# A change to a kernel

A Trainium2 kernel in Tile for eight cores. Each change is traced through the code before it is run; then its result is given, and at the end why.

## The inputs

From the reference program:

~~~python
D_MODEL = 1024
BATCH = 1
SEQ = 256
DEPTH = 2
CHUNK = 64
Q_BLOCK = 128
EPS = 1e-6
N_HEADS = 6
NOPE_DIM = 128
ROPE_DIM = 64
V_DIM = 128
Q_LORA = 384
KV_LORA = 256
ROPE_THETA = 10000.0
ATTN_WIDTH = N_HEADS * V_DIM
POOL_WINDOWS = (2, 4, 8, 16)
N_POOL_GROUPS = len(POOL_WINDOWS)
POOL_GROUP_DIM = 64
POOL_WIDTH = N_POOL_GROUPS * POOL_GROUP_DIM
MIX_WIDTH = ATTN_WIDTH + POOL_WIDTH
IN_COLS = Q_LORA + KV_LORA + ROPE_DIM + POOL_WIDTH
D_FF = 2816
N_EXPERTS = 8
TOP_K = 2
D_FF_EXPERT = 3584
N_DENSE = (DEPTH + 1) // 2
N_MOE = DEPTH // 2
kernel_name = "hybrid_mla_pool_moe_sandwich"
_drawn_inputs = setup_float32
def setup_float32(seed: int = 0) -> dict:
    key = jax.random.key(0)
    ks = iter(jax.random.split(key, 32))
    f32 = jnp.float32
    def w(shape, fan_in):
        return jax.random.normal(next(ks), shape, f32) * (fan_in ** -0.5)
    def gain(shape):
        return 1.0 + 0.05 * jax.random.normal(next(ks), shape, f32)
    return {
        "x": jax.random.normal(next(ks), (BATCH, SEQ, D_MODEL), f32),
        "attn_pre_g": gain((DEPTH, D_MODEL)),
        "attn_post_g": gain((DEPTH, D_MODEL)),
        "ffn_pre_g": gain((DEPTH, D_MODEL)),
        "ffn_post_g": gain((DEPTH, D_MODEL)),
        "w_in": w((DEPTH, D_MODEL, IN_COLS), D_MODEL),
        "q_norm_g": gain((DEPTH, Q_LORA)),
        "kv_norm_g": gain((DEPTH, KV_LORA)),
        "w_uq": w((DEPTH, Q_LORA, N_HEADS, NOPE_DIM + ROPE_DIM), Q_LORA),
        "w_ukv": w((DEPTH, KV_LORA, N_HEADS, NOPE_DIM + V_DIM), KV_LORA),
        "pool_w": w((DEPTH, N_POOL_GROUPS, POOL_GROUP_DIM, POOL_GROUP_DIM), POOL_GROUP_DIM),
        "pool_scale": gain((DEPTH, POOL_WIDTH)),
        "w_out": w((DEPTH, MIX_WIDTH, D_MODEL), MIX_WIDTH),
        "w_gate_d": w((N_DENSE, D_MODEL, D_FF), D_MODEL),
        "w_up_d": w((N_DENSE, D_MODEL, D_FF), D_MODEL),
        "w_down_d": w((N_DENSE, D_FF, D_MODEL), D_FF),
        "w_router": w((N_MOE, D_MODEL, N_EXPERTS), D_MODEL),
        "w_gate_e": w((N_MOE, N_EXPERTS, D_MODEL, D_FF_EXPERT), D_MODEL),
        "w_up_e": w((N_MOE, N_EXPERTS, D_MODEL, D_FF_EXPERT), D_MODEL),
        "w_down_e": w((N_MOE, N_EXPERTS, D_FF_EXPERT, D_MODEL), D_FF_EXPERT),
    }
def setup_float32(seed=0):
    import zlib
    import numpy as np
    out = dict(_drawn_inputs(seed))
    spreads = {}
    factors = {}
    for name, (base, spread) in spreads.items():
        noise = np.random.default_rng([zlib.crc32(name.encode()), seed]).standard_normal(out[name].shape)
        drawn = base * np.exp(spread * noise) if base else spread * noise
        out[name] = __import__('jax').numpy.asarray(drawn.astype(out[name].dtype))
    for name, factor in factors.items():
        out[name] = (out[name] * factor).astype(out[name].dtype)
    return out
def setup_inputs():
    return {k: jnp.asarray(v).astype(jnp.bfloat16) for k, v in setup_float32(0).items()}
~~~

## The kernel

This version passes the check below. Parts that the changes do not touch are left out, as marked.

~~~python
import contextlib
import numpy as np
import concourse.bass as bass
import concourse.tile as tile
from concourse import mybir
BF = mybir.dt.bfloat16
F32 = mybir.dt.float32
F16 = mybir.dt.float16
U32 = mybir.dt.uint32
AF = mybir.ActivationFunctionType
OP = mybir.AluOpType
AX = mybir.AxisListType
G8 = [list(range(8))]
C = 96
X = 128
B = dict(z0=1, a0=5, h0=1.5, f0a=0.5, f0=9.5, z1=9.5, a1=7)
W = dict(start=20, g0=9, tr=2, zo=3, z=22, sm=3, av=3, out0=8, out1=4, outf=13, sum=3, res0=4, res1=3, res2=15, h0=18, dn=3, rt=28, ps=4)
EPS = 1e-6
SCALE = 192.0 ** -0.5
NEG = -1.0e30
def input_shard_spec():
    c8 = ("core_a", "core_b", "hbm")
    return {
        "x": (None, c8, None),
        "w_out": (None, c8, None),
        "w_gate_d": (None, None, c8),
        "w_up_d": (None, None, c8),
        "w_down_d": (None, c8, None),
        "w_gate_e": (None, c8, None, None),
        "w_up_e": (None, c8, None, None),
        "w_down_e": (None, c8, None, None),
    }
def _tables():
    import ml_dtypes
    b16 = ml_dtypes.bfloat16
    p = np.arange(128)
    ident = np.eye(128, dtype=np.float32)
    z = np.zeros((128, 48), np.float32)
    z[p, 16 + p % 16] = 1.0
    tri = (p[:, None] < p[None, :]).astype(np.float32)
    cb = np.zeros((128, 624), np.float32)
    cb[:, 0:128] = ident
    cb[:, 128:176] = z
    cb[:, 176:304] = tri
    cb[0, 304:368] = 1.0
    cb[0, 432:496] = NEG
    for q in range(4):
        cb[q, 496 + 32 * q:528 + 32 * q] = 1.0
    qm = (p[:, None] % 32 == p[None, :] % 32).astype(np.float32)
    inv = 1.0 / (10000.0 ** (np.arange(0, 64, 2, dtype=np.float32) / 64.0))
    ang = np.arange(256, dtype=np.float32)[None, :] * inv.astype(np.float32)[:, None]
    cos, sin = np.cos(ang), np.sin(ang)
    cosf = np.concatenate([cos, cos], 0)
    sinf = np.concatenate([-sin, sin], 0)
    cf = np.zeros((128, 512), np.float32)
    cf[:, 0:128] = qm
    cf[0:64, 128:384] = cosf * SCALE
    cf[64:128, 128:384] = sinf * SCALE
    cf[:, 384:512] = 1 + np.arange(128)[None, :]
    pf = np.zeros((8, 128, 76), np.float32)
    pa = np.zeros((8, 128, 768), np.float32)
    t = np.arange(256)
    for c in range(8):
        for h in (0, 64):
            pf[c, h:h + 64, 0:32] = cosf[:, 32 * c:32 * c + 32]
            pf[c, h:h + 64, 32:64] = sinf[:, 32 * c:32 * c + 32]
        pf[c, :, 64] = 1.0 if c < 6 else 0.0
        pf[c, :, 65] = 1.0 if c == 6 else 0.0
        pf[c, :, 66] = 1.0 if c == 7 else 0.0
        pf[c, :, 67 + c] = 1.0
        if c >= 6:
            for half in range(2):
                win = (2, 4, 8, 16)[(c - 6) * 2 + half]
                start = np.maximum(t + 1 - win, 0)
                cnt = (t + 1 - start).astype(np.float32)
                a = ((t[None, :] >= start[:, None]) & (t[None, :] <= t[:, None])) / cnt[:, None]
                a = (a - np.eye(256)).T
# ... lines 78 to 81 left out
def kernel(tc, ins, outs):
    nc = tc.nc
    E = mybir.EngineType
    with tc.manual_schedule(engines={E.PE, E.Activation, E.DVE, E.SP}):
        _body(tc, ins, outs)
def _body(tc, ins, outs):
    nc = tc.nc
    EN = mybir.EngineType
    out = outs[0]
    cb_np, cf_np, pf_np, pa_np = _tables()
    cb_d = nc.inline_tensor(cb_np, name="tab_cb")
    cf_d = nc.inline_tensor(cf_np, name="tab_cf")
    pf_d = nc.inline_tensor(pf_np, name="tab_pf")
    pa_d = nc.inline_tensor(pa_np, name="tab_pa")
    SYNC = mybir.DependencyInfo(mybir.DependencyClass.Sync, mybir.DependencyReason.DATA)
    def after(inst, ev):
        if ev is not None:
            tc.add_manual_dep(inst.ins, ev.ins.name, SYNC, reason="pace")
        return inst
    LNEXP, SILU = "natural_log_exp_and_others", "silu_and_others"
    st = contextlib.ExitStack()
    with st:
        P = st.enter_context(tc.sbuf_pool(name="pers", bufs=1))
        GA = st.enter_context(tc.sbuf_pool(name="wa", bufs=2))
        GB = st.enter_context(tc.sbuf_pool(name="wb", bufs=4))
        PS = st.enter_context(tc.psum_pool(name="ps", bufs=8))
        def bank(dt=F32):
            return PS.tile([128, 512 if dt == F32 else 1024], dt, tag="bank", name="bank")
        def ring(pool=None):
            return (pool or GA).tile([128, 12288], BF, tag="ring", name="ring")
        ones = P.tile([128, 128], BF, name="ones")
        nc.vector.memset(ones[:], 1.0)
        epst = P.tile([128, 1], F32, name="epst")
        nc.vector.memset(epst[:], EPS)
        ln32 = P.tile([128, 1], F32, name="ln32")
        nc.vector.memset(ln32[:], float(np.log(32.0)))
        fill = P.tile([128, 256], BF, name="fill")
        nc.vector.memset(fill[:], 0.0)
        def warm(n):
            if n > 0:
                sc = bank()
                for _ in range(n):
                    nc.tensor.matmul(sc[:, 0:256], ones[:], fill[:], start=True, stop=True)
        w_in_t = {}
        def load_w_in(l, ev=None):
            t = ring()
            v = t[:].rearrange("p (k c) -> p k c", k=8)
            src = ins["w_in"][l].rearrange("(k p) c -> p k c", p=128)
            for a, b in ((384, 704), (0, 384), (704, 960)):
                after(nc.sync.dma_start(out=v[:, :, a:b], in_=src[:, :, a:b]), ev)
            w_in_t[l] = v
        def rope_columns(v, ev=None):
            for r in range(2):
                after(nc.gpsimd.tensor_copy(out=v[:, :, 960 + 64 * r:1024 + 64 * r], in_=v[:, :, 640:704]), ev)
                after(nc.gpsimd.tensor_copy(out=v[:, :, 1088 + 64 * r:1120 + 64 * r], in_=v[:, :, 672:704]), ev)
                after(nc.gpsimd.tensor_copy(out=v[:, :, 1120 + 64 * r:1152 + 64 * r], in_=v[:, :, 640:672]), ev)
        xb = P.tile([128, 256], BF, name="xb")
        cb = P.tile([128, 624], BF, name="cb")
        cf = P.tile([128, 512], F32, name="cf")
        qmat = cf[:, 0:128]
        ctab = cf[:, 128:384]
        iota = cf[:, 384:512]
        ident = cb[:, 0:128]
        gnames = ("attn_pre_g", "attn_post_g", "ffn_pre_g", "ffn_post_g")
        grow = P.tile([4, 8, 256], BF, name="grow")
        t0 = ring()
        w0 = t0[:].rearrange("p (k c) -> p k c", k=8)
        w_in_t[0] = w0
        wsrc = ins["w_in"][0].rearrange("(k p) c -> p k c", p=128)
        nc.sync.dma_start(out=w0[:, :, 384:704], in_=wsrc[:, :, 384:704])
        for q in range(4):
            (nc.scalar if q % 2 == 0 else nc.sync).dma_start(out=xb[q * 32:q * 32 + 32],
                                                             in_=ins["x"][0][:, q * 256:q * 256 + 256])
        nc.scalar.dma_start(out=cf[:, 0:128], in_=cf_d[:, 0:128])
        nc.sync.dma_start(out=cb[:], in_=cb_d[:, :])
        for i, nm in enumerate(gnames):
            nc.gpsimd.dma_start(out=grow[:, 2 * i:2 * i + 2],
                                                           in_=ins[nm].rearrange("l (q j) -> q l j", q=4))
        nc.sync.dma_start(out=w0[:, :, 0:384], in_=wsrc[:, :, 0:384])
        nc.sync.dma_start(out=w0[:, :, 704:960], in_=wsrc[:, :, 704:960])
        nc.scalar.preload_act_table_set(LNEXP)
        pid = nc.sync.partition_id()
        head = nc.sync.snap(pid % 6)
        pf = P.tile([128, 76], F32, name="pf")
        nc.sync.dma_start(out=pf[:], in_=pf_d[bass.ds(pid, 1), :, :].rearrange("o p w -> p (o w)"))
        at = {}
        def load_qkv(l, ev=None):
            qg = P.tile([128, 5], BF, name=f"qg{l}")
            after(nc.sync.dma_start(out=qg[:, 0:3], in_=ins["q_norm_g"][l].rearrange("(k p) -> p k", p=128)), ev)
            after(nc.sync.dma_start(out=qg[:, 3:5], in_=ins["kv_norm_g"][l].rearrange("(k p) -> p k", p=128)), ev)
            qgf = P.tile([128, 5], F32, name=f"qgf{l}")
            wuq = P.tile([128, 3, 256], BF, tag="wuq", name=f"wuq{l}")
            after(nc.sync.dma_start(
                out=wuq[:, :, 0:192],
                in_=ins["w_uq"][l].rearrange("(k p) h d -> p k h d", p=128)[:, :, bass.ds(head, 1), :]
                .rearrange("p k o d -> p k (o d)")), ev)
            wkv = P.tile([128, 2, 256], BF, tag="wkv", name=f"wkv{l}")
            after(nc.sync.dma_start(
                out=wkv[:],
                in_=ins["w_ukv"][l].rearrange("(k p) h d -> p k h d", p=128)[:, :, bass.ds(head, 1), :]
                .rearrange("p k o d -> p k (o d)")), ev)
            at["qkv", l] = (wuq, wkv, qgf)
            at["qkv_raw", l] = qg
        def fold_gains(l):
            wuq, wkv, qgf = at["qkv", l]
            fuq = P.tile([128, 3, 256], F16, tag="fuq", name=f"fuq{l}")
            fkv = P.tile([128, 2, 256], F16, tag="fkv", name=f"fkv{l}")
            for k in range(3):
                nc.vector.tensor_scalar(out=fuq[:, k, 0:192], in0=wuq[:, k, 0:192], scalar1=qgf[:, k:k + 1],
                                        scalar2=None, op0=OP.mult)
            for k in range(2):
                nc.scalar.activation(out=fkv[:, k], in_=wkv[:, k], func=AF.Copy, scale=qgf[:, 3 + k:4 + k])
            nc.vector.tensor_copy(out=fuq[:, :, 192:224], in_=fuq[:, :, 160:192])
            nc.vector.tensor_copy(out=fuq[:, :, 224:256], in_=fuq[:, :, 128:160])
            pw, psc = at["pool_raw", l]
            wp = P.tile([128, 2, 128], F16, tag="wp", name=f"wp{l}")
            for ch in range(2):
                nc.vector.scalar_tensor_tensor(out=wp[:, ch], in0=pw[:, ch], scalar=pf[:, 65 + ch:66 + ch],
                                               in1=psc[:, ch * 128:ch * 128 + 128], op0=OP.mult, op1=OP.mult)
            return fuq, fkv, wp
        def load_pool(l, ev=None):
            pw = P.tile([128, 2, 128], BF, tag="pw", name=f"pw{l}")
            nc.gpsimd.memset(pw[:], 0.0)
            for h in range(2):
                after(nc.sync.dma_start(out=pw[h * 64:h * 64 + 64, :, h * 64:h * 64 + 64],
                                        in_=ins["pool_w"][l].rearrange("(c h) i d -> h i c d", h=2)[h]), ev)
            psc = P.tile([128, 256], BF, tag="psc", name=f"psc{l}")
            after(nc.sync.dma_start(out=psc[:], in_=ins["pool_scale"][l].partition_broadcast(128)), ev)
            at["pool_raw", l] = (pw, psc)
        def prepare(l, ev=None):
            rope_columns(w_in_t[l], ev)
            after(nc.gpsimd.tensor_copy(out=at["qkv", l][2][:], in_=at["qkv_raw", l][:]), ev)
        def load_rest(l, ev=None):
            wo = P.tile([128, 1024], BF, tag="wo", name=f"wo{l}")
            after(nc.sync.dma_start(out=wo[:], in_=ins["w_out"][l]), ev)
            at["rest", l] = wo
        load_qkv(0)
        load_pool(0)
        prepare(0)
        pa = P.tile([128, 768], F16, name="pa")
        def load_tables(ev):
            after(nc.sync.dma_start(out=cf[:, 128:512], in_=cf_d[:, 128:512]), ev)
            after(nc.sync.dma_start(out=pa[:], in_=pa_d[bass.ds(pid, 1), :, :].rearrange("o p w -> p (o w)")), ev)
        dense = ring()
        wgd = dense[:, 0:2816].rearrange("p (k f) -> p k f", k=8)
# ... lines 227 to 229 left out
        def q_dense(ev):
            after(nc.sync.dma_start(out=wgd, in_=ins["w_gate_d"][0].rearrange("(k p) f -> p k f", p=128)), ev)
            after(nc.sync.dma_start(out=wud, in_=ins["w_up_d"][0].rearrange("(k p) f -> p k f", p=128)), ev)
        def q_dense_down(ev):
            after(nc.sync.dma_start(out=wdd[:, 0:2], in_=ins["w_down_d"][0, 0:256].rearrange("(c p) d -> p c d", p=128)), ev)
            after(nc.sync.dma_start(out=wdd[0:96, 2], in_=ins["w_down_d"][0, 256:352]), ev)
        def moe_views(t):
            return (t[:, 0:4096].rearrange("p (k f) -> p k f", k=8),
                    t[:, 4096:8192].rearrange("p (k f) -> p k f", k=8),
                    t[:, 8192:12288].rearrange("p (c d) -> p c d", c=4))
# ... lines 240 to 242 left out
        def moe_piece(g, piece, part, ev):
            if piece == 0 and part != 1:
                groups.append(moe_views(ring(GB if g < 4 or g == 6 else GA)))
            a, b, d = groups[g]
            lo, hi = {None: (0, 2), 0: (0, 1), 1: (1, 2)}[part]
            if piece < 8:
                w, src = (a, wgs) if piece < 4 else (b, wus)
                if g < 6:
                    k, c = slice(piece % 4 * 2 + lo, piece % 4 * 2 + hi), slice(0, 512)
                else:
                    k = slice(piece % 2 * 4 + 2 * lo, piece % 2 * 4 + 2 * hi)
                    c = slice(piece % 4 // 2 * 256, piece % 4 // 2 * 256 + 256)
                after(nc.sync.dma_start(out=w[:, k, c], in_=src[:, k, g * 512 + c.start:g * 512 + c.stop]), ev)
            else:
                c = slice(512 * lo, 512 * hi)
                after(nc.sync.dma_start(out=d[:, piece - 8, c], in_=wds[:, g * 4 + piece - 8, c]), ev)
        moe_list = [(g, p, None) for g in range(7) for p in range(12)]
        def moe_burst(n, ev):
            while n > 0 and moe_list:
                g, p, part = moe_list.pop(0)
                if part is None and n < 1:
                    moe_list.insert(0, (g, p, 1))
                    part = 0
                n -= 1 if part is None else 0.5
                moe_piece(g, p, part, ev)
        zsend = P.tile([128, 8, 32], F16, name="zsend")
        vp = P.tile([128, 2, 2, 128], F16, name="vp")
        nc.gpsimd.memset(vp[:], 0.0)
        gbt = P.tile([128, 8, 256], BF, name="gbt")
        def gain(i, eng):
            gps = bank()
            nc.tensor.matmul(gps[:], cb[0:4, 496:624], grow[:, 2 * i:2 * i + 2].rearrange("p a b -> p (a b)"),
                             start=True, stop=True)
            o = gbt[:, 2 * i:2 * i + 2].rearrange("p a b -> p (a b)")
            if eng == 0:
                nc.vector.tensor_copy(out=o, in_=gps[:])
            else:
                nc.scalar.copy(out=o, in_=gps[:])
        gb = {(nm, l): gbt[:, 2 * i + l] for i, nm in enumerate(gnames) for l in range(2)}
        def coll(dst, src, **kw):
            with tc.collective(replica_groups=G8, shared_outs=[dst], sems=1) as cc:
                (r,) = cc.sems
                inc = cc.remote_dma_broadcast_einops(dst, src, remote_sem=r, **kw)
                cc.wait_inc(r, inc, acquire=[dst])
        def rsqrt_mean(o, tot):
            nc.scalar.activation(out=o, in_=tot, func=AF.Ln, scale=1.0 / 1024, bias=epst[:])
            nc.scalar.activation(out=o, in_=o, func=AF.Exp, scale=-0.5)
        def transposed(h):
            hT = P.tile([128, 2, 4, 32], F16, tag="hT", name="hT")
            pts = [bank(F16) for _ in range(2)]
            for jj in range(2):
                nc.tensor.transpose(pts[jj][:, 0:128], h[:, jj * 128:jj * 128 + 128], idh[:])
            warm(W["tr"])
            nc.scalar.copy(out=hT[:, 0].rearrange("p b c -> p (b c)"), in_=pts[0][:, 0:128])
            ev = nc.vector.tensor_copy(out=hT[:, 1].rearrange("p b c -> p (b c)"), in_=pts[1][:, 0:128])
            return hT, ev
        def jhalf(w, n):
            return w.rearrange("p (q n j) -> p n q j", n=2, q=4)[:, n]
# ... lines 301 to 314 left out
        def residual(recv, gpost, gpre, mid=None):
            pt = summed(recv)
            stat = P.tile([128, 2, 3], F32, tag="stat", name="stat")
            junk = P.tile([128, 256], BF, tag="junk", name="junk")
            junk2 = P.tile([128, 256], F32, tag="junk2", name="junk2")
            u = P.tile([128, 256], F32, tag="u", name="u")
            sp = bank()
            for n in range(2):
                s_ = slice(n * 128, n * 128 + 128)
                nc.vector.tensor_tensor(out=u[:, s_], in0=pt[n][:, 0:128], in1=gpost[:, s_], op=OP.mult)
                nc.scalar.activation(out=junk[:, s_], in_=pt[n][:, 0:128], func=AF.Square, accum_out=stat[:, n, 0:1])
                nc.vector.scalar_tensor_tensor(out=junk2[:, s_], in0=u[:, s_], scalar=2.0, in1=x[:, s_],
                                               op0=OP.mult, op1=OP.mult, accum_out=stat[:, n, 1:2])
                nc.vector.scalar_tensor_tensor(out=junk2[:, s_], in0=u[:, s_], scalar=1.0, in1=u[:, s_],
                                               op0=OP.mult, op1=OP.mult, accum_out=stat[:, n, 2:3])
                warm(W[f"res{n}"])
                nc.tensor.matmul(sp[:, 0:3], qmat, stat[:, n], start=(n == 0), stop=(n == 1))
            if mid is None:
                warm(W["res2"])
            if mid is not None:
                mid[0](u)
                mid[1]()
            r1 = P.tile([128, 1], F32, tag="r1", name="r1")
            ss = P.tile([128, 2], F32, tag="ss", name="ss")
            a = P.tile([128, 1], F32, tag="a", name="a")
            r2 = P.tile([128, 1], F32, tag="r2", name="r2")
            tot = P.tile([128, 1], F32, tag="tot", name="tot", bufs=2) if mid is None else None
            nc.scalar.activation(out=r1[:], in_=sp[:, 0:1], func=AF.Ln, scale=1.0 / 1024, bias=epst[:])
            nc.scalar.copy(out=ss[:], in_=sp[:, 1:3])
            nc.scalar.activation(out=r1[:], in_=r1[:], func=AF.Exp, scale=-0.5)
            nc.scalar.activation(out=a[:], in_=ss[:, 1:2], func=AF.Identity, scale=r1[:], bias=ss[:, 0:1])
            nc.scalar.activation(out=r2[:], in_=a[:], func=AF.Ln, scale=r1[:], bias=state["tot"][:])
            nc.scalar.activation(out=r2[:], in_=r2[:], func=AF.Exp, scale=-0.5, bias=ln32[:])
            nc.vector.scalar_tensor_tensor(out=x[:], in0=u[:], scalar=r1[:], in1=x[:], op0=OP.mult, op1=OP.add)
            if mid is not None:
                mid[2](r1)
            h = P.tile([128, 256], F16, tag="h", name="h")
            for n in range(2):
                s_ = slice(n * 128, n * 128 + 128)
                hi = nc.vector.scalar_tensor_tensor(out=h[:, s_], in0=x[:, s_], scalar=r2[:], in1=gpre[:, s_],
                                                    op0=OP.mult, op1=OP.mult)
            if mid is None:
                nc.vector.scalar_tensor_tensor(out=tot[:], in0=a[:], scalar=r1[:], in1=state["tot"][:], op0=OP.mult, op1=OP.add)
                state["tot"] = tot
            return h, hi, r1, r2
        def send_partials(mms, dt, parts=2, late=None):
            recv = [P.tile([128, 1024], dt, tag=f"recv{n}", name=f"recv{n}") for n in range(2)]
            part = P.tile([128, 2, 1024], dt, tag="part", name="part")
# ... lines 363 to 370 left out
            pace = P.tile([128, 256], BF, tag="junk", name="pace")
# ... lines 372 to 380 left out
        def perm(t):
            return t.rearrange("p (s b i) -> p b s i", b=2, i=16)
        def attention(l, hT, bursts, idle=None):
            win = w_in_t[l]
            zkv, zq, zr, zu = [bank() for _ in range(4)]
            def zmm(bk, o, c0):
                for i, k in enumerate((0, 2, 4, 6, 1, 3, 5, 7)):
                    nc.tensor.matmul(bk[:, o * 32:o * 32 + 32], win[:, k, c0:c0 + 128],
                                     hT[:, k % 2, k // 2, :], start=(i == 0), stop=(i == 7))
# ... lines 390 to 393 left out
            sq = P.tile([128, 5, 32], BF, tag="sq", name="sq")
# ... lines 395 to 407 left out
            rz = P.tile([128, 64], F32, tag="rz", name="rz")
            nc.scalar.activation(out=rz[:], in_=sp[:, 0:64], func=AF.Ln, bias=epst[:])
            nc.scalar.activation(out=rz[:], in_=rz[:], func=AF.Exp, scale=-0.5)
            k1 = P.tile([128, 32], F32, tag="k1", name="k1")
            k2 = P.tile([128, 32], F32, tag="k2", name="k2")
            nc.vector.tensor_tensor(out=k1[:], in0=zr[:, 0:32], in1=pf[:, 0:32], op=OP.mult)
            nc.vector.tensor_tensor(out=k2[:], in0=zr[:, 32:64], in1=pf[:, 32:64], op=OP.mult)
            nc.vector.tensor_tensor(out=zsend[:, 7, :], in0=k1[:], in1=k2[:], op=OP.add)
            nc.vector.tensor_copy(out=zsend[:, 5:7].rearrange("p a b -> p (a b)"), in_=zu[:, 0:64])
            nc.vector.tensor_tensor(out=zsend[:, 3:5], in0=zkv[:, 0:64].rearrange("p (c t) -> p c t", c=2),
                                    in1=rz[:, 32:64].unsqueeze(1).to_broadcast([128, 2, 32]), op=OP.mult)
            zi = nc.vector.tensor_tensor(out=zsend[:, 0:3], in0=zq[:, 0:96].rearrange("p (c t) -> p c t", c=3),
                                         in1=rz[:, 0:32].unsqueeze(1).to_broadcast([128, 3, 32]), op=OP.mult)
            warm(W["z"])
            zall = P.tile([128, 8, 256], F16, tag="all", name="zall")
            coll(zall[:], zsend[:].rearrange("p a b -> p (a b)"), repeat="R p f -> S p R f")
            bursts[0](zi)
            fuq, fkv, wp = fold_gains(l)
            wo = at["rest", l]
            def zc(ch):
                return zall[:, :, ch * 32:ch * 32 + 32]
            zt = P.tile([128, 4, 8, 32], F16, tag="zt", name="zt")
# ... lines 430 to 432 left out
            def zb(ch, blk):
                return zt[:, ch - 3, blk * 4:blk * 4 + 4, :].rearrange("p a b -> p (a b)")
# ... lines 435 to 443 left out
            qn = P.tile([128, 256], F16, tag="qn", name="qn")
            nc.scalar.activation(out=qn[:], in_=qp[:, 0:256], func=AF.Copy, scale=SCALE)
            kn = P.tile([128, 256], F16, tag="kn", name="kn")
            nc.scalar.copy(out=kn[:], in_=kp[:, 0:256])
            qr = P.tile([128, 256], F16, tag="qr", name="qr")
# ... lines 449 to 472 left out
            v = P.tile([128, 2, 128], F16, tag="v", name="v")
            nc.scalar.copy(out=v[:].rearrange("p a b -> p (a b)"), in_=vpp[:, 0:256])
            mx = P.tile([128, 2], F32, tag="mx", name="mx")
            sm = P.tile([128, 2], F32, tag="sm", name="sm")
            ri = P.tile([128, 2], F32, tag="ri", name="ri")
            pe = P.tile([128, 384], F16, tag="pe", name="pe")
            pT = P.tile([128, 384], F16, tag="pT", name="pT")
            dg = P.tile([128, 2, 128], F16, tag="dg", name="dg")
# ... lines 481 to 504 left out
            aT = P.tile([128, 2, 8, 16], F16, tag="aT", name="aT")
# ... lines 506 to 511 left out
            def mms(b, n, i):
                bk = bank()
                nc.tensor.matmul(bk[:, 0:256], aT[:, b].rearrange("p s i -> p (s i)"),
                                 jhalf(wo[:], n)[:, 2 * i:2 * i + 2], start=True, stop=True)
                return bk
# ... lines 517 to 522 left out
        ss0 = P.tile([128, 1], F32, name="ss0")
        junk0 = P.tile([128, 256], BF, tag="junk", name="junk0")
        nc.scalar.activation(out=junk0[:], in_=xb[:], func=AF.Square, accum_out=ss0[:])
        x = P.tile([128, 256], F32, name="x")
        nc.vector.tensor_copy(out=x[:], in_=xb[:])
        idh = P.tile([128, 128], F16, name="idh")
        nc.vector.tensor_copy(out=idh[:], in_=ident)
        warm(W["start"])
        p0 = bank()
        nc.tensor.matmul(p0[:, 0:1], qmat, ss0[:], start=True, stop=True)
        r0 = P.tile([128, 1], F32, tag="r2", name="r0")
        rsqrt_mean(r0[:], p0[:, 0:1])
        tot0 = P.tile([128, 1], F32, tag="tot", name="tot0", bufs=2)
        gain(0, 0)
        warm(W["g0"])
        h = P.tile([128, 256], F16, tag="h", name="h")
# ... lines 539 to 542 left out
        def z0_event(ev):
            load_tables(ev)
            load_rest(0, ev)
            q_dense(ev)
            moe_burst(B["z0"], ev)
        def a0_event(ev):
            q_dense_down(ev)
            moe_burst(B["a0"], ev)
        def idle0():
            for i in range(1, 4):
                gain(i, 1)
# ... lines 554 to 556 left out
        hT, ev = transposed(h)
        warm(W["h0"])
        hall = P.tile([128, 8, 256], F16, tag="all", name="hall")
# ... lines 560 to 565 left out
        gT = P.tile([128, 3, 2, 8, 16], BF, tag="gT", name="gT")
        for fc in range(3):
# ... lines 568 to 574 left out
            sg = P.tile([128, 512], F32, tag="sg", name="sg")
            nc.scalar.activation(out=sg[0:m, 0:256], in_=gu[0:m, 0:256], func=AF.Silu)
            nc.vector.tensor_tensor(out=gT[0:m, fc], in0=perm(sg[0:m, 0:256]), in1=perm(gu[0:m, 256:512]), op=OP.mult)
        nc.scalar.preload_act_table_set(LNEXP)
        def dmms(b, n, i):
            bk = bank()
            for fc in range(3):
                m = 128 if fc < 2 else 96
                nc.tensor.matmul(bk[:, 0:256], gT[0:m, fc, b].rearrange("p s i -> p (s i)"),
                                 jhalf(wdd[0:m, fc], n)[:, 2 * i:2 * i + 2], start=(fc == 0), stop=(fc == 2))
            return bk
        warm(W["dn"])
        recv, e = send_partials(dmms, BF, late=lambda ev: moe_burst(B["f0a"], ev))
        warm(W["outf"])
        prepare(1, e)
        moe_burst(B["f0"], e)
        wr = P.tile([128, 8, 8], BF, name="wr")
        after(nc.sync.dma_start(out=wr[:], in_=ins["w_router"][0].rearrange("(k p) e -> p k e", p=128)), e)
        gpk = P.tile([128, 8], BF, name="gpk")
        after(nc.sync.dma_start(out=gpk[:], in_=ins["ffn_pre_g"][1].rearrange("(k p) -> p k", p=128)), e)
        h, _, _, _ = residual(recv, gb["ffn_post_g", 0], gb["attn_pre_g", 1])
        hT, _ = transposed(h)
        wrf = P.tile([128, 8, 8], F32, name="wrf")
        idf = P.tile([128, 128], F32, name="idf")
        lx = P.tile([32, 8], F32, name="lx")
        def logits(t, dst_bank):
            pt = bank()
            for jj in range(2):
                nc.tensor.transpose(pt[:, jj * 128:jj * 128 + 128], t[:, jj * 128:jj * 128 + 128], idf[:])
            tT = P.tile([128, 2, 4, 32], F32, tag="tT", name="tT")
            nc.vector.tensor_copy(out=tT[:].rearrange("p a b c -> p (a b c)"), in_=pt[:, 0:256])
            return tT
        def logits_mm(tT, bk):
            for k in range(8):
                nc.tensor.matmul(bk[0:32, 0:8], tT[:, k % 2, k // 2, :], wrf[:, k, :], start=(k == 0), stop=(k == 7))
        def z1_event(ev):
            moe_burst(B["z1"], ev)
            after(nc.gpsimd.tensor_copy(out=idf[:], in_=ident), ev)
            after(nc.gpsimd.tensor_tensor(out=wrf[:], in0=wr[:], in1=gpk[:].unsqueeze(2).to_broadcast([128, 8, 8]), op=OP.mult), ev)
        def idle1():
            tT = logits(x, None)
            lb = bank()
            logits_mm(tT, lb)
            nc.vector.tensor_copy(out=lx[:], in_=lb[0:32, 0:8])
        recv = attention(1, hT, (z1_event, lambda ev: moe_burst(B["a1"], ev)), idle1)
        hold = {}
        def mid0(u):
            hold["tT"] = logits(u, None)
        def mid1():
            hold["lb"] = bank()
            logits_mm(hold["tT"], hold["lb"])
        hm = P.tile([128, 4, 2, 256], F16, tag="all", name="hm")
        lg = P.tile([32, 8], F32, name="lg")
        v8 = P.tile([32, 8], F32, name="v8")
        gt = P.tile([32, 4], F32, name="gt")
        def top(r1):
            nc.vector.scalar_tensor_tensor(out=lg[:], in0=hold["lb"][0:32, 0:8], scalar=r1[0:32], in1=lx[:], op0=OP.mult, op1=OP.add)
            nc.vector.max(out=v8[:], in_=lg[:])
            nc.vector.tensor_tensor(out=gt[:, 0:1], in0=v8[:, 1:2], in1=v8[:, 0:1], op=OP.subtract)
# ... lines 634 to 636 left out
        i8 = P.tile([32, 8], U32, name="i8")
        nc.vector.max_index(out=i8[:], in_max=v8[:], in_values=lg[:])
        i8f = P.tile([32, 2], F32, name="i8f")
        nc.vector.tensor_scalar(out=i8f[:], in0=i8[:, 0:2], scalar1=1.0, scalar2=None, op0=OP.add)
        m0 = P.tile([32, 8], F32, name="m0")
        m1 = P.tile([32, 8], F32, name="m1")
        gs = P.tile([32, 8], F32, name="gs")
# ... lines 644 to 649 left out
        ge = P.tile([128, 2], F32, name="ge")
        hmv = hm[:].rearrange("p q b f -> p (q b) f")
        with tc.collective(replica_groups=G8, shared_outs=[hmv, ge[:]], sems=2) as cc:
            i0 = cc.remote_dma_broadcast_einops(hmv, h[:], remote_sem=cc.sems[0],
                                                repeat="R (q i) f -> S (R i) q f", sizes=dict(q=8))
            i1 = cc.remote_dma_broadcast_einops(ge[:], gs[:], remote_sem=cc.sems[1],
                                                rearrange="R (b i) S -> S (R i) b", sizes=dict(b=2))
            cc.wait_inc(cc.sems[1], i1, acquire=[ge[:]])
            cc.wait_inc(cc.sems[0], i0, acquire=[hmv])
        moe_burst(99, gev)
        mkb = P.tile([128, 2], BF, name="mkb")
        nc.vector.tensor_scalar(out=mkb[:], in0=ge[:], scalar1=0.0, scalar2=None, op0=OP.is_gt)
        mk = P.tile([128, 2], F32, name="mk")
        nc.vector.tensor_scalar(out=mk[:], in0=ge[:], scalar1=0.0, scalar2=None, op0=OP.is_gt)
        yb = [bank(), bank()]
        def zero(bk, first):
            nc.tensor.matmul(bk[:, 0:4 * C], fill[:, 0:128], cb[:, 0:4 * C], start=first, stop=not first)
        for n in range(2):
            zero(yb[n], True)
        warm(W["rt"])
        pp = bank()
        tri = cb[:, 176:304]
        nc.tensor.matmul(pp[:, 0:2], tri, mkb[:, 0:2], start=True, stop=False)
        nc.tensor.matmul(pp[:, 1:2], ones[:], mkb[:, 0:1], start=False, stop=True)
        cnt = bank()
        nc.tensor.matmul(cnt[0:1, 0:1], ones[:, 0:1], mkb[:, 0:1], start=True, stop=False)
        nc.tensor.matmul(cnt[0:1, 0:1], ones[:, 0:1], mkb[:, 1:2], start=False, stop=True)
        pos = P.tile([128, 2], F32, name="pos")
        nc.vector.scalar_tensor_tensor(out=pos[:], in0=pp[:, 0:2], scalar=1.0, in1=mk[:], op0=OP.add, op1=OP.mult)
        warm(W["ps"])
        sel = P.tile([128, 2, C], F16, name="sel")
        selg = P.tile([128, 2, C], F16, name="selg")
        nc.vector.tensor_tensor(out=sel[:], in0=iota[:, 0:C].unsqueeze(1).to_broadcast([128, 2, C]),
                                in1=pos[:].unsqueeze(2).to_broadcast([128, 2, C]), op=OP.is_equal)
        hg = P.tile([128, 8, C], F16, name="hg")
# ... lines 685 to 693 left out
        cnti = P.tile([1, 1], mybir.dt.int32, name="cnti")
# ... lines 695 to 698 left out
        def overflow(ob):
            wk = ring()
            F = 256
# ... lines 702 to 709 left out
            po = P.tile([128, 2], F32, name="po")
            nc.vector.tensor_scalar(out=po[:], in0=pos[:], scalar1=float(-C), scalar2=None, op0=OP.add)
            with tc.For_i(0, 2, 1):
# ... lines 713 to 715 left out
                for half in range(2):
                    bk = bank()
                    for kk in range(4):
                        k = half * 4 + kk
                        for b in range(2):
                            nc.tensor.matmul(bk[:, kk * X:kk * X + X], hm[:, k // 2, b, (k % 2) * 128:(k % 2) * 128 + 128],
                                             s2[:, b], start=(b == 0), stop=(b == 1))
                    nc.vector.tensor_copy(out=hg2[:, half * 4:half * 4 + 4].rearrange("p a b -> p (a b)"), in_=bk[:, 0:4 * X])
                for b in range(2):
                    nc.vector.tensor_scalar(out=s2[:, b], in0=iota[:, 0:X], scalar1=po[:, b:b + 1], scalar2=ge[:, b:b + 1],
                                            op0=OP.is_equal, op1=OP.mult)
                nc.vector.tensor_scalar(out=po[:], in0=po[:], scalar1=float(-X), scalar2=None, op0=OP.add)
                tb = bank(BF)
                for b in range(2):
                    nc.tensor.transpose(tb[0:X, b * 128:b * 128 + 128], s2[:, b], ident)
                nc.vector.tensor_copy(out=sT2[:], in_=tb[0:X, 0:256])
                y2b = [bank(), bank()]
                for n in range(2):
                    nc.tensor.matmul(y2b[n][0:X, :], cb[32:33, 304:304 + X], cb[32:33, 0:512], start=True, stop=False)
                with tc.For_i(0, 3584 // F, 1) as f:
                    nc.sync.dma_start(out=wg2, in_=wgs[:, :, bass.ds(f * F, F)])
                    nc.sync.dma_start(out=wu2, in_=wus[:, :, bass.ds(f * F, F)])
                    nc.sync.dma_start(out=wd2, in_=wds[:, bass.ds(f * 2, 2), :])
                    gu = bank()
                    for w, o in ((wg2, 0), (wu2, 256)):
# ... lines 741 to 744 left out
                    sg = P.tile([128, 512], F32, tag="sg", name="sg2")[:, 0:2 * X]
                    nc.scalar.activation(out=sg, in_=gu[:, 0:2 * X], func=AF.Exp, scale=-1.0)
                    nc.vector.tensor_scalar(out=sg, in0=sg, scalar1=1.0, scalar2=None, op0=OP.add)
                    nc.vector.reciprocal(out=sg, in_=sg)
                    nc.vector.tensor_tensor(out=sg, in0=sg, in1=gu[:, 0:2 * X], op=OP.mult)
                    nc.vector.tensor_tensor(out=g2, in0=sg, in1=gu[:, 256:256 + 2 * X], op=OP.mult)
                    for c in range(2):
                        for n in range(2):
                            nc.tensor.matmul(y2b[n][0:X, :], g2[:, c * X:c * X + X], wd2[:, c, n * 512:n * 512 + 512],
                                             start=False, stop=False)
                for n in range(2):
                    nc.tensor.matmul(y2b[n][0:X, :], cb[32:33, 304:304 + X], cb[32:33, 0:512], start=False, stop=True)
                for n in range(2):
                    nc.vector.tensor_copy(out=y2[:, n * 512:n * 512 + 512], in_=y2b[n][0:X, :])
                for i in range(4):
                    nc.tensor.matmul(ob[i][:], sT2[:, (i % 2) * 128:(i % 2) * 128 + 128],
                                     jhalf(y2, i // 2), start=False, stop=False)
        selT = P.tile([C, 256], F16, name="selT")
        def down(g, gTe, ns=(0, 1), fcs=range(4)):
            wd = groups[g][2]
            for n in ns:
                for fc in fcs:
                    for q in range(4):
                        o = q * 256 + n * 128
                        nc.tensor.matmul(yb[n][:, q * C:q * C + C], wd[:, fc, o:o + 128], gTe[:, fc],
                                         start=False, stop=False)
        def gate_up(bk, w, fcs=range(4)):
            for fc in fcs:
                for k in range(8):
                    nc.tensor.matmul(bk[:, fc * C:fc * C + C], w[:, k, fc * 128:fc * 128 + 128], hg[:, k],
                                     start=(k == 0), stop=(k == 7))
        def glu(gp, up, gTe, o, n):
            sg = P.tile([128, 512], F32, tag="sg", name="sg")
            nc.scalar.activation(out=sg[:, 0:n * C], in_=gp[:, o * C:(o + n) * C], func=AF.Silu)
            nc.vector.tensor_tensor(out=gTe[:, o:o + n].rearrange("p a b -> p (a b)"), in0=sg[:, 0:n * C],
                                    in1=up[:, o * C:(o + n) * C], op=OP.mult)
        def finish_groups():
            for n in range(2):
                zero(yb[n], False)
            yt = []
            for n in range(2):
                yT = P.tile([128, 4, C], BF, tag=f"yT{n}", name=f"yT{n}")
                (nc.vector.tensor_copy if n == 0 else nc.scalar.copy)(
                    out=yT[:].rearrange("p a b -> p (a b)"), in_=yb[n][:, 0:4 * C])
                yt.append(yT)
            return yt
        def turned(yt):
            ys = P.tile([128, 2, 512], BF, tag="zt", name="ys")[0:C]
            for n in range(2):
                tb = bank(BF)
                for q in range(4):
                    nc.tensor.transpose(tb[0:C, q * 128:q * 128 + 128], yt[n][:, q], ident)
                (nc.scalar.copy if n == 0 else nc.vector.tensor_copy)(out=ys[:, n], in_=tb[0:C, 0:512])
            return ys
        prev = None
        for g in range(7):
# ... lines 801 to 808 left out
            gTe = P.tile([128, 4, C], BF, tag="gTe", name="gTe", bufs=2)
# ... lines 810 to 819 left out
        sg = P.tile([128, 512], F32, tag="sg", name="sg")
# ... lines 821 to 825 left out
        for o in (0, 2):
            nc.vector.tensor_tensor(out=gTe[:, o:o + 2].rearrange("p a b -> p (a b)"), in0=sg[:, o * C:(o + 2) * C],
                                    in1=up[o // 2][:, o * C:(o + 2) * C], op=OP.mult)
        ob = []
        for i in range(4):
            bk = bank()
            nc.tensor.matmul(bk[:], selT[:, (i % 2) * 128:(i % 2) * 128 + 128], ys[:, i // 2], start=True, stop=False)
            ob.append(bk)
        ysb = P.tile([C, 2, 4, 128], BF, name="ysb")
        for n in range(2):
            for hf in range(2):
                yd = bank()
                for fc in range(4):
                    nc.tensor.matmul(yd[0:C, 0:256], gTe[:, fc], jhalf(groups[6][2][:, fc], n)[:, 2 * hf:2 * hf + 2],
                                     start=(fc == 0), stop=(fc == 3))
                (nc.scalar.copy if hf == 0 else nc.vector.tensor_copy)(
                    out=ysb[:, n, 2 * hf:2 * hf + 2].rearrange("p a b -> p (a b)"), in_=yd[0:C, 0:256])
        total = nc.values_load(cnti[0:1, 0:1], engines=[EN.PE, EN.DVE, EN.Activation, EN.SP, EN.Pool], min_val=0, max_val=256)
        with tc.If(total > C):
            overflow(ob)
        def smms(b, n, i):
            bk = ob[n * 2 + b]
            nc.tensor.matmul(bk[:], selT[:, b * 128:b * 128 + 128], ysb[:, n].rearrange("p a b -> p (a b)"), start=False, stop=True)
            return bk
        recv, _ = send_partials(smms, BF, 1)
        pt = summed(recv)
        junk = P.tile([128, 256], BF, tag="junk", name="junkf")
        ssf = P.tile([128, 2], F32, tag="ssf", name="ssf")
        u = P.tile([128, 256], F32, tag="u", name="uf")
# ... lines 855 to 860 left out
        r1 = P.tile([128, 1], F32, tag="r1", name="rf")
        rsqrt_mean(r1[:], sp[:, 0:1])
        xo = P.tile([128, 256], BF, name="xo")
        nc.vector.scalar_tensor_tensor(out=xo[:], in0=u[:], scalar=r1[:], in1=x[:], op0=OP.mult, op1=OP.add)
        xall = P.tile([128, 8, 256], BF, tag="all", name="xall")
# ... lines 866 to 874 left out
~~~

## The check

Each version is built for the chip and then run in the instruction-level simulator with its race detector on. The run must end, and the outputs must be finite and agree with the reference within bounds. A version can fail by a data race, a semaphore race, a deadlock, NaN or inf, wrong values, a read of memory that it has not written, or a refusal by the build. The simulator fills memory that was never written with NaN and refuses most reads of bytes that still belong to an earlier tile. Tile gives a tile its slot at its first write; tiles of one tag take their slots in the order in which the code first writes them, while other ready work may be reordered; a deadlock over slots is found when the kernel is built.

## Change 1, to the kernel above

~~~diff
--- before.py
+++ after.py
@@ -13,7 +13,7 @@
 G8 = [list(range(8))]
 C = 96
 X = 128
-B = dict(z0=1, a0=5, h0=1.5, f0a=0.5, f0=9.5, z1=9.5, a1=7)
+B = dict(p0=0.5, z0=1.5, a0=5, h0=1.5, f0a=0.5, f0=11, z1=9.5, a1=7.5)
 W = dict(start=20, g0=9, tr=2, zo=3, z=22, sm=3, av=3, out0=8, out1=4, outf=13, sum=3, res0=4, res1=3, res2=15, h0=18, dn=3, rt=28, ps=4)
 EPS = 1e-6
 SCALE = 192.0 ** -0.5
@@ -38,7 +38,7 @@
     z = np.zeros((128, 48), np.float32)
     z[p, 16 + p % 16] = 1.0
     tri = (p[:, None] < p[None, :]).astype(np.float32)
-    cb = np.zeros((128, 624), np.float32)
+    cb = np.zeros((128, 752), np.float32)
     cb[:, 0:128] = ident
     cb[:, 128:176] = z
     cb[:, 176:304] = tri
@@ -46,17 +46,17 @@
     cb[0, 432:496] = NEG
     for q in range(4):
         cb[q, 496 + 32 * q:528 + 32 * q] = 1.0
+    cb[:, 624:752] = 1 + p[None, :]
     qm = (p[:, None] % 32 == p[None, :] % 32).astype(np.float32)
     inv = 1.0 / (10000.0 ** (np.arange(0, 64, 2, dtype=np.float32) / 64.0))
     ang = np.arange(256, dtype=np.float32)[None, :] * inv.astype(np.float32)[:, None]
     cos, sin = np.cos(ang), np.sin(ang)
     cosf = np.concatenate([cos, cos], 0)
     sinf = np.concatenate([-sin, sin], 0)
-    cf = np.zeros((128, 512), np.float32)
+    cf = np.zeros((128, 384), np.float32)
     cf[:, 0:128] = qm
     cf[0:64, 128:384] = cosf * SCALE
     cf[64:128, 128:384] = sinf * SCALE
-    cf[:, 384:512] = 1 + np.arange(128)[None, :]
     pf = np.zeros((8, 128, 76), np.float32)
     pa = np.zeros((8, 128, 768), np.float32)
     t = np.arange(256)
@@ -136,11 +136,11 @@
                 after(nc.gpsimd.tensor_copy(out=v[:, :, 1088 + 64 * r:1120 + 64 * r], in_=v[:, :, 672:704]), ev)
                 after(nc.gpsimd.tensor_copy(out=v[:, :, 1120 + 64 * r:1152 + 64 * r], in_=v[:, :, 640:672]), ev)
         xb = P.tile([128, 256], BF, name="xb")
-        cb = P.tile([128, 624], BF, name="cb")
-        cf = P.tile([128, 512], F32, name="cf")
+        cb = P.tile([128, 752], BF, name="cb")
+        cf = P.tile([128, 384], F32, name="cf")
         qmat = cf[:, 0:128]
         ctab = cf[:, 128:384]
-        iota = cf[:, 384:512]
+        iota = cb[:, 624:752]
         ident = cb[:, 0:128]
         gnames = ("attn_pre_g", "attn_post_g", "ffn_pre_g", "ffn_post_g")
         grow = P.tile([4, 8, 256], BF, name="grow")
@@ -153,7 +153,8 @@
             (nc.scalar if q % 2 == 0 else nc.sync).dma_start(out=xb[q * 32:q * 32 + 32],
                                                              in_=ins["x"][0][:, q * 256:q * 256 + 256])
         nc.scalar.dma_start(out=cf[:, 0:128], in_=cf_d[:, 0:128])
-        nc.sync.dma_start(out=cb[:], in_=cb_d[:, :])
+        nc.scalar.dma_start(out=cb[0:4, 304:624], in_=cb_d[0:4, 304:624])
+        nc.sync.dma_start(out=cb[:, 0:304], in_=cb_d[:, 0:304])
         for i, nm in enumerate(gnames):
             nc.gpsimd.dma_start(out=grow[:, 2 * i:2 * i + 2],
                                                            in_=ins[nm].rearrange("l (q j) -> q l j", q=4))
@@ -166,9 +167,9 @@
         nc.sync.dma_start(out=pf[:], in_=pf_d[bass.ds(pid, 1), :, :].rearrange("o p w -> p (o w)"))
         at = {}
         def load_qkv(l, ev=None):
-            qg = P.tile([128, 5], BF, name=f"qg{l}")
-            after(nc.sync.dma_start(out=qg[:, 0:3], in_=ins["q_norm_g"][l].rearrange("(k p) -> p k", p=128)), ev)
-            after(nc.sync.dma_start(out=qg[:, 3:5], in_=ins["kv_norm_g"][l].rearrange("(k p) -> p k", p=128)), ev)
+            qrow = P.tile([5, 128], BF, tag="qrow", name=f"qrow{l}")
+            after(nc.sync.dma_start(out=qrow[0:3], in_=ins["q_norm_g"][l].rearrange("(k p) -> k p", p=128)), ev)
+            after(nc.sync.dma_start(out=qrow[3:5], in_=ins["kv_norm_g"][l].rearrange("(k p) -> k p", p=128)), ev)
             qgf = P.tile([128, 5], F32, name=f"qgf{l}")
             wuq = P.tile([128, 3, 256], BF, tag="wuq", name=f"wuq{l}")
             after(nc.sync.dma_start(
@@ -181,7 +182,7 @@
                 in_=ins["w_ukv"][l].rearrange("(k p) h d -> p k h d", p=128)[:, :, bass.ds(head, 1), :]
                 .rearrange("p k o d -> p k (o d)")), ev)
             at["qkv", l] = (wuq, wkv, qgf)
-            at["qkv_raw", l] = qg
+            at["qkv_raw", l] = qrow
         def fold_gains(l):
             wuq, wkv, qgf = at["qkv", l]
             fuq = P.tile([128, 3, 256], F16, tag="fuq", name=f"fuq{l}")
@@ -210,7 +211,6 @@
             at["pool_raw", l] = (pw, psc)
         def prepare(l, ev=None):
             rope_columns(w_in_t[l], ev)
-            after(nc.gpsimd.tensor_copy(out=at["qkv", l][2][:], in_=at["qkv_raw", l][:]), ev)
         def load_rest(l, ev=None):
             wo = P.tile([128, 1024], BF, tag="wo", name=f"wo{l}")
             after(nc.sync.dma_start(out=wo[:], in_=ins["w_out"][l]), ev)
@@ -220,7 +220,8 @@
         prepare(0)
         pa = P.tile([128, 768], F16, name="pa")
         def load_tables(ev):
-            after(nc.sync.dma_start(out=cf[:, 128:512], in_=cf_d[:, 128:512]), ev)
+            after(nc.sync.dma_start(out=cf[:, 128:384], in_=cf_d[:, 128:384]), ev)
+            after(nc.sync.dma_start(out=cb[:, 624:752], in_=cb_d[:, 624:752]), ev)
             after(nc.sync.dma_start(out=pa[:], in_=pa_d[bass.ds(pid, 1), :, :].rearrange("o p w -> p (o w)")), ev)
         dense = ring()
         wgd = dense[:, 0:2816].rearrange("p (k f) -> p k f", k=8)
@@ -257,7 +258,7 @@
                 c = slice(512 * lo, 512 * hi)
                 after(nc.sync.dma_start(out=d[:, piece - 8, c], in_=wds[:, g * 4 + piece - 8, c]), ev)
         moe_list = [(g, p, None) for g in range(7) for p in range(12)]
-        def moe_burst(n, ev):
+        def moe_burst(n, ev=None):
             while n > 0 and moe_list:
                 g, p, part = moe_list.pop(0)
                 if part is None and n < 1:
@@ -265,6 +266,7 @@
                     part = 0
                 n -= 1 if part is None else 0.5
                 moe_piece(g, p, part, ev)
+        moe_burst(B["p0"])
         zsend = P.tile([128, 8, 32], F16, name="zsend")
         vp = P.tile([128, 2, 2, 128], F16, name="vp")
         nc.gpsimd.memset(vp[:], 0.0)
@@ -418,6 +420,9 @@
                                     in1=rz[:, 32:64].unsqueeze(1).to_broadcast([128, 2, 32]), op=OP.mult)
             zi = nc.vector.tensor_tensor(out=zsend[:, 0:3], in0=zq[:, 0:96].rearrange("p (c t) -> p c t", c=3),
                                          in1=rz[:, 0:32].unsqueeze(1).to_broadcast([128, 3, 32]), op=OP.mult)
+            qgp = bank(BF)
+            nc.tensor.transpose(qgp[:, 0:5], at["qkv_raw", l][:], ident[0:5, 0:5])
+            nc.scalar.copy(out=at["qkv", l][2][:], in_=qgp[:, 0:5])
             warm(W["z"])
             zall = P.tile([128, 8, 256], F16, tag="all", name="zall")
             coll(zall[:], zsend[:].rearrange("p a b -> p (a b)"), repeat="R p f -> S p R f")
@@ -588,10 +593,9 @@
         warm(W["outf"])
         prepare(1, e)
         moe_burst(B["f0"], e)
-        wr = P.tile([128, 8, 8], BF, name="wr")
-        after(nc.sync.dma_start(out=wr[:], in_=ins["w_router"][0].rearrange("(k p) e -> p k e", p=128)), e)
-        gpk = P.tile([128, 8], BF, name="gpk")
-        after(nc.sync.dma_start(out=gpk[:], in_=ins["ffn_pre_g"][1].rearrange("(k p) -> p k", p=128)), e)
+        wrow = P.tile([8, 2048], BF, tag="grow", name="wrow")
+        after(nc.sync.dma_start(out=wrow[:, 0:1024], in_=ins["w_router"][0].rearrange("(k p) e -> k (p e)", p=128)), e)
+        after(nc.sync.dma_start(out=wrow[:, 1024:1152], in_=ins["ffn_pre_g"][1].rearrange("(k p) -> k p", p=128)), e)
         h, _, _, _ = residual(recv, gb["ffn_post_g", 0], gb["attn_pre_g", 1])
         hT, _ = transposed(h)
         wrf = P.tile([128, 8, 8], F32, name="wrf")
@@ -610,8 +614,16 @@
         def z1_event(ev):
             moe_burst(B["z1"], ev)
             after(nc.gpsimd.tensor_copy(out=idf[:], in_=ident), ev)
-            after(nc.gpsimd.tensor_tensor(out=wrf[:], in0=wr[:], in1=gpk[:].unsqueeze(2).to_broadcast([128, 8, 8]), op=OP.mult), ev)
         def idle1():
+            wrp, wgp = bank(BF), bank(BF)
+            for ex in range(8):
+                nc.tensor.transpose(wrp[:, ex * 8:ex * 8 + 8],
+                                    wrow[:, 0:1024].rearrange("k (p e) -> k e p", e=8)[:, ex], ident[0:8, 0:8])
+            nc.tensor.transpose(wgp[:, 0:8], wrow[:, 1024:1152], ident[0:8, 0:8])
+            gpk = P.tile([128, 8], F32, name="gpk")
+            nc.vector.tensor_copy(out=gpk[:], in_=wgp[:, 0:8])
+            nc.vector.tensor_tensor(out=wrf[:], in0=wrp[:, 0:64].rearrange("p (e k) -> p k e", e=8),
+                                    in1=gpk[:].unsqueeze(2).to_broadcast([128, 8, 8]), op=OP.mult)
             tT = logits(x, None)
             lb = bank()
             logits_mm(tT, lb)
@@ -832,14 +844,15 @@
             nc.tensor.matmul(bk[:], selT[:, (i % 2) * 128:(i % 2) * 128 + 128], ys[:, i // 2], start=True, stop=False)
             ob.append(bk)
         ysb = P.tile([C, 2, 4, 128], BF, name="ysb")
-        for n in range(2):
-            for hf in range(2):
-                yd = bank()
-                for fc in range(4):
+        units = [(n, hf, bank()) for n in range(2) for hf in range(2)]
+        for fcs in ((0, 1, 2), (3,)):
+            for n, hf, yd in units:
+                for fc in fcs:
                     nc.tensor.matmul(yd[0:C, 0:256], gTe[:, fc], jhalf(groups[6][2][:, fc], n)[:, 2 * hf:2 * hf + 2],
                                      start=(fc == 0), stop=(fc == 3))
-                (nc.scalar.copy if hf == 0 else nc.vector.tensor_copy)(
-                    out=ysb[:, n, 2 * hf:2 * hf + 2].rearrange("p a b -> p (a b)"), in_=yd[0:C, 0:256])
+        for n, hf, yd in units:
+            (nc.scalar.copy if hf == 0 else nc.vector.tensor_copy)(
+                out=ysb[:, n, 2 * hf:2 * hf + 2].rearrange("p a b -> p (a b)"), in_=yd[0:C, 0:256])
         total = nc.values_load(cnti[0:1, 0:1], engines=[EN.PE, EN.DVE, EN.Activation, EN.SP, EN.Pool], min_val=0, max_val=256)
         with tc.If(total > C):
             overflow(ob)
~~~

### Trace

1. The diff, hunk by hunk.
 - `B` gains `p0=0.5` and changes z0, f0 and a1 (counts of expert-weight pieces).
 - The `cb` table grows from 624 to 752 columns, with 1..128 in 624:752; the `cf` table shrinks from 512 to 384 columns. The tiles follow, and `iota` becomes `cb[:, 624:752]`, now BF.
 - The one DMA into all of `cb` becomes `cb[0:4, 304:624]` on the scalar queue and `cb[:, 0:304]` on sync.
 - `load_qkv` fills `qrow` [5,128] (tag `qrow`) in place of `qg` [128,5]; `prepare` loses its gpsimd copy into `qgf`.
 - `load_tables` loads `cf[:, 128:384]` and `cb[:, 624:752]`.
 - `moe_burst` gets a default `ev=None` and is called once early.
 - `attention` adds a PE transpose of `qrow` into `bank(BF)` and a scalar copy into `qgf`.
 - `wr` and `gpk` become `wrow` [8,2048] in tag `grow`; `z1_event` loses the `wrf` product; `idle1` gains nine transposes, a copy and a product.
 - The last down projection holds four `yd` banks together, fc 0..2 first and then fc 3.

2. Bursts. Does the half-piece arithmetic still hold? p0: `n=0.5`, popped (0,0,None), (0,0,1) pushed back, part 0 loaded, n=0; the ring is appended as `piece == 0 and part != 1`. z0 with 1.5: (0,0,1) costs 0.5 and appends no ring, then (0,1,None) costs 1. a0: pieces 2..6. h0 with 1.5: piece 7, then the first half of piece 8. f0a: the second half. f0 with 11: pieces 9, 10, 11 of group 0 and 0..7 of group 1, 20 in all. z1 with 9.5 reaches 29.5, a1 with 7.5 reaches 37, so group 3 (piece 36) opens. Groups 0..3 take the four GB slots; group 4 starts at piece 48, in the closing `moe_burst(99, gev)`. Each piece is loaded once. `after` returns the instruction when `ev is None`.

3. `qrow`. Is slot reuse sound with bufs=1? `wuq` has the same tag discipline and is filled in the same `load_qkv(l)`, and its reader `fold_gains(l)` comes after the new transpose in `attention`. Any place for `load_qkv(1)` that was legal for `wuq` therefore follows the read of `qrow0` too. The transpose takes [5,128] to `qgp[:, 0:5]`, BF into a BF bank with a 5x5 identity. The Trainium skill's PSUM page has 2-byte transposes write two slots per word, the odd last one paired with zero; column 5 becomes zero and nobody reads it. ScalarE reads PSUM legally and writes `qgf` in F32 before `fold_gains` reads it. Rows 0:3 are the q gains and 3:5 the kv gains, as `qgf[:, 3 + k]` expects.

4. Router weights. `wrow` is 2048 x 2 = 4096 bytes, `grow` 8 x 256 x 2 = 4096 bytes. The last readers of `grow` are the `gain(i, 1)` calls in `idle0`, before `wrow` is first written in code order. The index: `wrow[k, p*8+e]` is w_router[128k+p, e]; transpose `ex` gives `wrp[p, ex*8+k]`, and `"p (e k) -> p k e"` returns [p,k,e]. The product has one PSUM input and one SBUF input, on VectorE. `wrf` is written before `logits_mm` in the same function, and `mid1` comes later. Eight columns per transpose, starting at multiples of 16 bytes, make whole word pairs. This part stands.

5. The `yd` banks. Is the pool of eight exceeded? `ob` holds 4 and `units` 4, which is exactly 8. `yb` was read by `finish_groups`, and `up` by the glu products printed above, so earlier banks have their last readers before these. The copies release the units before the `tc.If`. Each group has its own bank with `start` at fc 0 and `stop` at fc 3, so interleaving the four does not clear another group's bits. No cycle appears.

6. `iota` in BF. Integers up to 128 are exact in 8 significant bits. `is_equal` against F32 `pos` compares after conversion to fp32, which the VectorE page of the Trainium skill gives as the internal precision. The DMA for 624:752 is in `load_tables`, called in `z0_event`, long before `sel`.

7. `cb`. Which bytes are written now? Columns 0:304 on all 128 partitions, columns 304:624 on partitions 0..3 only, columns 624:752 on all. Partitions 4..127 of columns 304:624 have no writer among the printed lines; before, `cb_d[:, :]` put zeros there.
 Readers: `gain` takes `cb[0:4, 496:624]`, covered. `ident` (0:128) and `tri` (176:304) are covered. The nonzero mask entries in 304:496 are on row 0, covered; the attention lines that use them are left out.
 `zero` takes `cb[:, 0:4 * C]`. With C = 96 that is columns 0:384 on 128 partitions. Columns 304..383, 80 of them, on partitions 4..127 are therefore read without ever being written.

8. Does anything shield that read? `zero(yb[n], True)` runs for n = 0 and 1 right after `yb` is made, under no condition, and `finish_groups` defines two more calls. The stationary operand is `fill[:, 0:128]`, all 0.0, so finite data of any value gave zero; that is why the identity and other constants could serve as moving data. The unwritten bytes hold NaN in the simulator, and 0 x NaN is NaN. Output column j sums all 128 partitions, so columns 304..383 of `yb` would become NaN, within the q = 3 block 288..383. `down` then accumulates on top with `start=False`. `cb` is a single-use tile of pool `pers` with its own tag, so no earlier write under that name fills the gap.

9. A second reader of the same gap is `overflow`: `cb[32:33, 304:304 + X]` and `cb[32:33, 0:512]`, row 32, also unwritten past column 303. It runs only if `total > C`, while step 8 runs always.

10. Weighing. Bursts, `qrow`, `wrow`, `iota` and the eight banks close. The `zero` matmul meets never-written SBUF on every schedule, and the printed code before it shows no earlier fault. The NaN that would follow is the consequence of that read. The forecast is a failure by reading memory that was never written, at the first `zero(yb[0], True)`.

Verdict before the run: it reads memory that it has not written, or goes out of bounds (chance of passing: 3 in 100).

### Result

The version read memory that it had not written, or went out of bounds.

~~~text
concourse.bass_interp.WorkerFailure: Worker process crashed during simulation: 1 (exit code 1), 2 (exit code 1), 4 (exit code 1), 5 (exit code 1), 6 (exit code 1), 8 (exit code 1)
Worker 1 raised RuntimeError: Attempt to read data for sbuf tensor cb_117 (id: 11) accessed memory that's partially uninitialized
(The other workers' errors are in this exception's `raised`, and on stderr.)
~~~

## Trying a fix

Steps 7 to 9 found this: the message's partially uninitialized `cb_117` is the `cb` tile, whose partitions 4 to 127 lack columns 304:624. It names no reader. Loading that block in `load_tables` serves both `zero` and row 32 in `overflow`, and keeps the early loads short.

~~~diff
--- before.py
+++ after.py
@@ -222,4 +222,5 @@
         def load_tables(ev):
             after(nc.sync.dma_start(out=cf[:, 128:384], in_=cf_d[:, 128:384]), ev)
+            after(nc.sync.dma_start(out=cb[4:128, 304:624], in_=cb_d[4:128, 304:624]), ev)
             after(nc.sync.dma_start(out=cb[:, 624:752], in_=cb_d[:, 624:752]), ev)
             after(nc.sync.dma_start(out=pa[:], in_=pa_d[bass.ds(pid, 1), :, :].rearrange("o p w -> p (o w)")), ev)
~~~

The four loads now tile all 752 columns on 128 partitions without overlap, and `load_tables` precedes `zero` and `overflow` in program order, so Tile makes their reads wait. No space or bank is added; one paced DMA is. The build already accepted the slots. What remains is a left-out reader of the block placed before `bursts[0](zi)`, or a numerical fault that the crash hid; both look unlikely. Chance of passing: 90 in 100.

The patched version passed the check.

The run confirms that loading partitions 4 to 127 of columns 304:624 ends the refused read, and that no fault behind it fails this check; the version was not run on a chip. The patch cures the fault and keeps the split, the BF `iota`, `qrow` and `wrow`. It gives up only the saving of that block's load. Nothing printed shows whether `overflow` ran, so its reads of row 32 are not proven by the pass.

## Why change 1 failed

The deciding rule is the check's own: SBUF bytes that nothing has written may not be read by a matmul such as `zero`, even where zero weights would cancel them. Before the change, the whole-tile load `nc.sync.dma_start(out=cb[:], in_=cb_d[:, :])` put the table's zeros there. The message names no instruction; `zero` is the unconditional printed reader of those bytes, and whether a left-out line read them first is open.

On a chip (not run) the stationary `fill` in `zero` is zero, so finite leftovers still give zero, while a NaN or inf left in those bytes would spoil `yb`. In `overflow` the weights `cb[32:33, 304:304 + X]` would be leftovers themselves, and row 32 of `ident` multiplies them by 1.0, so wrong sums could follow there.

The trace in hindsight. Step 7 decided the case, by listing the three DMAs against the columns that `zero` reads; step 8 showed that the read is unconditional. Both hold.

Step 9's row 32 in `overflow` is a second reader of the same gap, and the added load writes it too. The patched version keeps the bursts, `qrow`, `wrow`, the BF `iota` and the four `yd` banks, so its pass agrees with steps 2 to 6 as far as this check reaches. Step 4 assumed where `idle0` is called, and step 5 the banks allocated in the final group; both rest on left-out lines.

That `zero` is the read that failed is an inference from the printed code. The patched version cannot single it out, because it fills the block for every reader that comes after `load_tables`.

To carry over. When one whole-tile load is split into loads of the parts in use, list every reader of that tile by rows and columns, including matmuls that use it only as filler against zero weights or as a source of zeros.
